# A change to a kernel

A Trainium2 kernel in raw Bass. Each change is traced through the code before it is run; then its result is given, and at the end why.

## The inputs

From the reference program:

~~~python
D_MODEL = 2048
BATCH = 1
SEQ = 256
DEPTH = 2
GRID_W = 64
CTX_LEN = 256
Q_BLOCK = 128
ROPE_THETA = 10000.0
EPS = 1e-6
ALPHA = (2 * DEPTH) ** 0.25
BETA = (8 * DEPTH) ** -0.25
N_EVEN = (DEPTH + 1) // 2
N_ODD = DEPTH // 2
CONV_WIDTH = D_MODEL // 2
CONV_SIZE = 3
MLA_HEADS = D_MODEL // 256
MLA_Q_RANK = 512
MLA_KV_RANK = 512
MLA_NOPE = 128
MLA_ROPE = 64
MLA_V = 128
MIX_EVEN = CONV_WIDTH + MLA_HEADS * MLA_V
EVEN_IN = 3 * CONV_WIDTH + MLA_Q_RANK + MLA_KV_RANK + MLA_ROPE + MIX_EVEN
GQA_HEAD_DIM = 128
GQA_HEADS = D_MODEL // GQA_HEAD_DIM
GQA_KV_HEADS = GQA_HEADS // 4
GQA_GROUP = GQA_HEADS // GQA_KV_HEADS
MIX_ODD = GQA_HEADS * GQA_HEAD_DIM
ODD_IN = MIX_ODD + 2 * GQA_KV_HEADS * GQA_HEAD_DIM + MIX_ODD
DEPTH_2 = 1
W_BRANCH = D_MODEL // 2
N_BRANCH = 3
NA_HEADS = 16
NA_HEAD_DIM = W_BRANCH // NA_HEADS
NA_WIN_H = 8
NA_WIN_W = 16
POOL_WINDOWS = (2, 4, 8, 16)
POOL_GROUPS = len(POOL_WINDOWS)
POOL_GROUP_DIM = W_BRANCH // POOL_GROUPS
RWKV_LORA = 64
def setup_inputs(seed=0):
    out = dict(first_inputs(seed))
    for name, value in second_inputs(seed + 1).items():
        if name != "x":
            out[name + "_2"] = value
    return out
def setup_inputs(seed=0):
    import zlib
    import numpy as np
    out = dict(_drawn_inputs(seed))
    spreads = {}
    factors = {'ctx': 8.0,
     'c_ctx': 4.717,
     'b_mod': 8.0,
     'a_q_norm': 8.0,
     'a_w_qb': 8.0,
     'a_kv_norm': 8.0,
     'a_w_kvb': 4.69,
     'c_w_in': 3.213,
     'c_q_norm': 8.0,
     'c_k_norm': 8.0,
     'c_w_out': 3.177,
     'norm_g_2': 3.87,
     'b_mod_2': 3.977,
     'na_rpb_2': 200.0,
     'pool_scale_2': 14.931,
     'rw_w2_2': 8.0,
     'rw_k_k_2': 128.843,
     'rw_k_a_2': 4.744,
     'rw_lnx_g_2': 64.0,
     'rw_lnx_b_2': 200.0}
    for name, (base, spread) in spreads.items():
        noise = np.random.default_rng([zlib.crc32(name.encode()), seed]).standard_normal(out[name].shape)
        drawn = base * np.exp(spread * noise) if base else spread * noise
        out[name] = jnp.asarray(drawn.astype(out[name].dtype))
    for name, factor in factors.items():
        out[name] = (out[name] * factor).astype(out[name].dtype)
    return out
~~~

## The kernel

This version passes the check below. Parts that the changes do not touch are left out, as marked.

~~~python
import math
from contextlib import ExitStack
import concourse.bass as bass
from concourse import mybir
F32 = mybir.dt.float32
ALU = mybir.AluOpType
ACT = mybir.ActivationFunctionType
AX = mybir.AxisListType.X
ds = bass.ds
P = 128
D = 2048
SEQ = 256
W = D // 2
KD = D // P
NCH = 512
DEPTH = 2
ALPHA = (2 * DEPTH) ** 0.25
EPS = 1e-6
# ... lines 19 to 21 left out
C_Q, C_K, C_V, C_GATE, C_END = 0, 2048, 2560, 3072, 5120
(H_NQ, H_NK, H_NV, H_NG, H_PU, H_PG, H_RR, H_RK, H_RV, H_RG, H_LORA, H_MERGE) = (
    [W * i for i in range(11)] + [10 * W + 128])
LAT, ALL4 = (0, 1), (0, 1, 2, 3)
# ... lines 26 to 30 left out
def all_dma(eng, pairs, sem):
    for dst, src in pairs:
        eng.dma_start(dst, src).then_inc(sem, 16)
    return 16 * len(pairs)
# ... lines 35 to 39 left out
def gemm(nc, name, act_tile, KT, segments, kmap="kp", side=None):
# ... lines 41 to 45 left out
        stage = [st.enter_context(nc.sbuf_tensor(f"{name}_o{s}", [P, 4, NCH], F32)) for s in range(2)]
        ps = [st.enter_context(nc.psum_tensor(f"{name}_ps{s}", [P, 4, NCH], F32)) for s in range(2)]
        w_loaded = [[nc.alloc_semaphore(f"{name}_w_loaded{s}{q}") for q in range(NQ)] for s in range(2)]
        products_done = [nc.alloc_semaphore(f"{name}_products_done{s}") for s in range(2)]
        evicted = [nc.alloc_semaphore(f"{name}_evicted{s}") for s in range(2)]
        stored = [nc.alloc_semaphore(f"{name}_stored{s}") for s in range(2)]
        side_programs = side(st) if side else None
        block = st.enter_context(nc.Block())
# ... lines 54 to 79 left out
        def _(sp):
            for s in range(2):
                seed(sp, *w_loaded[s], products_done[s], evicted[s], stored[s])
            def piece(seg, s, c0, n, use, tile):
                wait(sp, products_done[s], tile)
                src = seg[0].rearrange(view, p=P)
                for q in range(NQ):
                    sp.dma_start(wbuf[s][:, q * KQ:(q + 1) * KQ, :n],
                                 src[:, q * KQ:(q + 1) * KQ, ds(c0, n)]).then_inc(w_loaded[s][q], 16)
            walk(sp, piece)
# ... lines 90 to 116 left out
def turn(nc, name, ident, tiles, width, out, norm=False, scale=None, shift=None):
    KT = width // P
    NB = (KT + 3) // 4
# ... lines 120 to 126 left out
        stat = st.enter_context(nc.sbuf_tensor(f"{name}_stat", [P, 4], F32))
# ... lines 128 to 130 left out
        ready, turned, squared, rooted = [nc.alloc_semaphore(f"{name}_{s}")
                                          for s in ("ready", "turned", "squared", "rooted")]
        block = st.enter_context(nc.Block())
        per_slot, plan = [0, 0], []
        for n, (tb, terms) in enumerate(tiles):
# ... lines 136 to 157 left out
        def _(sp):
            for n, tb, terms, s, loads, count in plan:
                if n >= 2:
                    sp.wait_ge(turned, NB * (n - 1))
                all_dma(sp, loads, loaded[s])
# ... lines 163 to 188 left out
        def _(act):
            for n, tb, terms, s, loads, count in plan:
                if norm:
                    act.wait_ge(squared, n + 1)
                    act.activation(stat[:, 2:3], stat[:, 1:2], ACT.Sqrt).then_inc(rooted, 1)
                evict(act, n, tb, 1)
        @block.tensor
        def _(pe):
            per = [(NB + 1) // 2, NB // 2]
            for n, tb, terms, s, loads, count in plan:
                pe.wait_ge(ready, n + 1)
                for b in range(NB):
                    if n >= 1:
                        pe.wait_ge(read_out[b % 2], per[b % 2] * (n - 1) + b // 2 + 1)
                    for k in range(4 * b, min(KT, 4 * b + 4)):
                        mm = pe.transpose(ps[b % 4][:, (k % 4) * P:(k % 4 + 1) * P],
                                          buf[s][:, k * P:(k + 1) * P], ident)
                    mm.then_inc(turned, 1)
# ... lines 207 to 212 left out
        loaded, added, turned = [nc.alloc_semaphore(f"{name}_{s}")
                                 for s in ("loaded", "added", "turned")]
        block = st.enter_context(nc.Block())
        total = 16 * sum(len(j[0]) + len(j[1] or []) for j in jobs)
        @block.sync
        def _(sp):
            for n, (rows, plus, _out) in enumerate(jobs):
                for tile, parts in ((a[n], rows), (b[n], plus or [])):
                    r = 0
                    for src in parts:
                        sp.dma_start(tile[r:r + src.shape[0], :], src).then_inc(loaded, 16)
                        r += src.shape[0]
        @block.vector
        def _(v):
            v.wait_ge(loaded, total)
            for n, (rows, plus, _out) in enumerate(jobs):
                if plus:
                    v.tensor_tensor(a[n][:, :], a[n][:, :], b[n][:, :], ALU.add)
            v.drain()
            v.sem_inc(added, 1)
            for n, (rows, plus, o) in enumerate(jobs):
                v.wait_ge(turned, n + 1)
                v.tensor_copy(o, ps[n][:, :R[n]])
        @block.tensor
        def _(pe):
            pe.wait_ge(added, 1)
            for n in range(len(jobs)):
                pe.transpose(ps[n][:, :R[n]], a[n][:, :], ident[:R[n], :R[n]]).then_inc(turned, 1)
# ... lines 241 to 243 left out
        gate = st.enter_context(nc.sbuf_tensor(f"{name}_gate", [P, 2 * NG, D], F32))
        affine = st.enter_context(nc.sbuf_tensor(f"{name}_affine", [P, 2, D], F32))
        xb = [st.enter_context(nc.sbuf_tensor(f"{name}_x{s}", [P, D], F32)) for s in range(2)]
        yb = [st.enter_context(nc.sbuf_tensor(f"{name}_y{s}", [P, D], F32)) for s in range(2)]
        stat = st.enter_context(nc.sbuf_tensor(f"{name}_stat", [P, 8], F32))
        vec_loaded, squared, rooted, normed = [nc.alloc_semaphore(f"{name}_{s}")
                                               for s in ("vec_loaded", "squared", "rooted", "normed")]
        loaded = [nc.alloc_semaphore(f"{name}_loaded{s}") for s in range(2)]
        stored = [nc.alloc_semaphore(f"{name}_stored{s}") for s in range(2)]
        block = st.enter_context(nc.Block())
        rows = [r for pair in gates for r in pair]
        @block.sync
        def _(sp):
            for n, (x, y, dst, g) in enumerate(tiles):
                s = n % 2
                sp.wait_ge(stored[s], 16 * (n // 2))
                all_dma(sp, [(xb[s][:, :], x), (yb[s][:, :], y)], loaded[s])
                if n == 0:
                    all_dma(sp, [(gate[:, j, :], r.partition_broadcast(P)) for j, r in enumerate(rows)]
                            + [(affine[:, 0, :], gain.partition_broadcast(P))]
                            + ([(affine[:, 1, :], bias.partition_broadcast(P))] if layer_norm else []), vec_loaded)
# ... lines 265 to 295 left out
        def _(act):
            for n, (x, y, dst, g) in enumerate(tiles):
                act.wait_ge(squared, n + 1)
                act.activation(stat[:, 4:5], stat[:, 3:4], ACT.Sqrt).then_inc(rooted, 1)
                act.wait_ge(normed, n + 1)
                act.dma_start(dst, xb[n % 2][:, :]).then_inc(stored[n % 2], 16)
            for s in range(2):
                act.wait_ge(stored[s], 16 * ((len(tiles) + 1 - s) // 2))
# ... lines 304 to 310 left out
        cs = st.enter_context(nc.sbuf_tensor(f"{name}_cs", [P, 2, 2, d], F32))
        gb = st.enter_context(nc.sbuf_tensor(f"{name}_g", [P, 2, d], F32))
        stat = st.enter_context(nc.sbuf_tensor(f"{name}_stat", [P, 4, hmax], F32))
        half = st.enter_context(nc.sbuf_tensor(f"{name}_half", [P, hmax], F32))
        tables, squared, rooted, done, half_made = [nc.alloc_semaphore(f"{name}_{s}")
                                                    for s in ("tables", "squared", "rooted", "done", "half_made")]
        loaded = [nc.alloc_semaphore(f"{name}_loaded{s}") for s in range(2)]
        stored = [nc.alloc_semaphore(f"{name}_stored{s}") for s in range(2)]
        n_tables = 2 + len(gains or [])
        def load(pool, n):
            arr, H = items[n][:2]
            pool.dma_start(buf[n % 2][:, :H * d].rearrange("p (h d) -> p h d", h=H), arr).then_inc(loaded[n % 2], 16)
# ... lines 323 to 379 left out
        block = st.enter_context(nc.Block())
        block.vector(vector_program)
        block.gpsimd(gpsimd_program)
def attention(nc, name, ident, loops, heads, q_tiles, parts, q_src, k_src, v_src, dv, out,
# ... lines 384 to 395 left out
    slot = {(kind, p, h, t): 4 * b + j for b, (w, p, l) in enumerate(banks) for j, (kind, h, t) in enumerate(l)}
    with ExitStack() as st:
        def sb(n, shape):
            return st.enter_context(nc.sbuf_tensor(f"{name}_{n}", shape, F32))
# ... lines 400 to 408 left out
        stat = sb("stat", [P, 4, UN])
# ... lines 410 to 416 left out
        block = st.enter_context(nc.Block())
# ... lines 418 to 447 left out
        def _(pe):
            def body(o, i, it):
# ... lines 450 to 452 left out
                for b, (w, p, entries) in enumerate(banks):
                    for j, (kind, h, t) in enumerate(entries):
                        src = (qb if kind == "q" else kb)[h][p][:, t, :]
# ... lines 456 to 522 left out
        def _(act):
            def body(o, i, it):
                wait(act, p_turned, it * UN)
                wait(act, scaled, it * UN)
                for u in range(UN):
                    n = P * len(key_tiles[u % q_tiles])
                    wait(act, maxed, it * UN + (u + 1))
                    act.activation(prob[u][:, :n], ps[u][:, :n], ACT.Exp, bias=stat[:, 1, u:u + 1],
                                   scale=1.0 if bias else scale, accum_out=stat[:, 2, u:u + 1]).then_inc(exped, 1)
# ... lines 532 to 538 left out
        def _(pool):
            def body(o, i, it):
                for u in range(UN):
                    wait(pool, scaled, it * UN + (u + 1))
                    pool.dma_start(out(o, i, u // q_tiles, u % q_tiles), ost[u][:, :]).then_inc(stored, 16)
                pool.wait_ge(stored, it * n_store + n_store)
                pool.sem_inc(out_free, 1)
            bodies(pool, body)
def short_conv(nc, name, proj, conv_w, out):
    def make(st):
# ... lines 549 to 554 left out
        stored = [nc.alloc_semaphore(f"{name}_stored{s}") for s in range(2)]
        def load(pool, n):
            s, r = n % 2, padded_row(n)
            all_dma(pool, [(cc[s][:, j, :], proj[r + j - 1:r + j - 1 + P, W:2 * W]) for j in range(3)]
                    + [(cu[s][:, j, :], proj[r + j - 1:r + j - 1 + P, 2 * W:3 * W]) for j in range(3)]
                    + [(cb[s][:, :], proj[r:r + P, 0:W])], loaded[s])
# ... lines 561 to 587 left out
def partial_mods(nc, name, cond, jobs):
    pairs = 3 * D // NCH // 2
    def make(st):
# ... lines 591 to 594 left out
        def gpsimd_program(pool):
            seed(pool, *acc_free)
            def load(w, s, c0):
                pool.dma_start(wbuf[s][:, :, :], w.rearrange("(p k) n -> p k n", p=P)[:, :, ds(c0, NCH)]
                               ).then_inc(loaded[s], 16)
# ... lines 600 to 631 left out
def sum_mods(nc, name, jobs):
    NC = 3 * D // NCH
    with ExitStack() as st:
# ... lines 635 to 638 left out
        made, summed, copied = [nc.alloc_semaphore(f"{name}_{s}") for s in ("made", "summed", "copied")]
        loaded, stored = [[nc.alloc_semaphore(f"{name}_{n}{s}") for s in range(2)] for n in ("loaded", "stored")]
        block = st.enter_context(nc.Block())
        @block.sync
        def _(sp):
            for n, (src, dst) in enumerate(jobs):
                if n >= 2:
                    sp.wait_ge(summed, NC * (n - 1))
                sp.dma_start(part[n % 2][:, :], src).then_inc(loaded[n % 2], 16)
        @block.vector
        def _(v):
            v.memset(ones[:, :], 1.0).then_inc(made, 1)
        @block.tensor
        def _(pe):
            pe.wait_ge(made, 1)
            for n in range(len(jobs)):
                pe.wait_ge(loaded[n % 2], 16 * (n // 2 + 1))
                for c in range(NC):
                    m = n * NC + c
                    if m >= 8:
                        pe.wait_ge(copied, m - 7)
                    pe.matmul(ps[m % 8][:, :], ones[:, :], part[n % 2][:, c * NCH:(c + 1) * NCH],
                              start=True, stop=True).then_inc(summed, 1)
# ... lines 662 to 674 left out
def pooling(nc, name, proj, mix, pool_w, pool_scale, out):
    G, GD = 4, W // 4
    with ExitStack() as st:
# ... lines 678 to 683 left out
        ps = [st.enter_context(nc.psum_tensor(f"{name}_ps{b}", [P, 2, GD], F32)) for b in range(G)]
        py = [st.enter_context(nc.psum_tensor(f"{name}_py{b}", [P, 2, GD], F32)) for b in range(G)]
        loaded, pooled, copied, mapped, scaled, stored = [
            nc.alloc_semaphore(f"{name}_{s}") for s in ("loaded", "pooled", "copied", "mapped", "scaled", "stored")]
        block = st.enter_context(nc.Block())
        @block.sync
        def _(sp):
            all_dma(sp, [(u[:, t, :], proj[padded_row(t):padded_row(t) + P, H_PU:H_PG]) for t in range(2)]
                    + [(mx[:, g, :, :], mix[g].rearrange("(t p) q -> p t q", p=P)) for g in range(G)]
                    + [(pw[:, g, :, :], pool_w[g].rearrange("(t p) q -> p t q", p=P)) for g in range(G)]
                    + [(sc[:, :], pool_scale.partition_broadcast(P))], loaded)
            sp.wait_ge(scaled, G)
            n = all_dma(sp, [(out[t * P:(t + 1) * P, :], y[:, t, :]) for t in range(2)], stored)
            sp.wait_ge(stored, n)
# ... lines 698 to 714 left out
        def _(act):
            for g in range(G):
                act.wait_ge(pooled, g + 1)
                act.activation(diff[:, g, :, :], ps[g][:, :, :], ACT.Copy).then_inc(copied, 1)
        @block.vector
        def _(v):
            v.wait_ge(loaded, 16 * (3 + 2 * G))
            for g in range(G):
                v.wait_ge(mapped, g + 1)
                s = sc[:, g * GD:(g + 1) * GD].unsqueeze(1).broadcast_to([P, 2, GD])
                v.tensor_tensor(y[:, :, g * GD:(g + 1) * GD], py[g][:, :, :], s, ALU.mult).then_inc(scaled, 1)
NH, HD = 16, 64
F_A, F_B, F_K, F_BH, F_KH, F_WC, F_V, F_R = range(8)
def rwkv_mix(nc, name, proj, I, rw):
    mixed, feat = rw["mixed"], rw["feat"]
    def make(st):
        def sb(n, shape):
            return st.enter_context(nc.sbuf_tensor(f"{name}_{n}", shape, F32))
        z = [sb(f"z{j}", [P, 3, W]) for j in range(3)]
        vec, kk, stat, half = sb("vec", [P, 4, W]), sb("kk", [P, W]), sb("stat", [P, 4, NH]), sb("half", [P, NH])
        vec_loaded, loaded, squared, rooted, done, stored, half_made = [nc.alloc_semaphore(f"{name}_{s}") for s in (
            "vec_loaded", "loaded", "squared", "rooted", "done", "stored", "half_made")]
        def gpsimd_program(pool):
# ... lines 738 to 740 left out
            for n in range(4):
                r, rows = padded_row(n), slice(n * P, (n + 1) * P)
# ... lines 743 to 749 left out
                pool.tensor_tensor(stat[:, 1, :], stat[:, 0, :], half[:, :], ALU.pow).then_inc(rooted, 1)
# ... lines 751 to 755 left out
        def vector_program(v):
            v.wait_ge(vec_loaded, 64)
            for n in range(4):
# ... lines 759 to 772 left out
                v.tensor_reduce(stat[:, 0, :], z[1][:, 1, :].rearrange("p (h c) -> p h c", h=NH), AX,
                                ALU.add).then_inc(squared, 1)
                v.wait_ge(rooted, n + 1)
# ... lines 776 to 784 left out
def rwkv_features(nc, name, ident, proj, I, C, rw):
    feat, bonus = rw["feat"], rw["bonus"]
    with ExitStack() as st:
        def sb(n, shape):
            return st.enter_context(nc.sbuf_tensor(f"{name}_{n}", shape, F32))
# ... lines 790 to 798 left out
        stat = sb("stat", [P, 4, NH])
        ps = [st.enter_context(nc.psum_tensor(f"{name}_ps{b}", [P, W], F32)) for b in range(4)]
        loaded = [nc.alloc_semaphore(f"{name}_loaded{s}") for s in range(2)]
        (vec_loaded, lora_turned, lora_ready, pre_done, pre_biased, gates_ready,
         sums_done, exps_ready, feats_done) = [nc.alloc_semaphore(f"{name}_{s}") for s in (
             "vec_loaded", "lora_turned", "lora_ready", "pre_done", "pre_biased",
             "gates_ready", "sums_done", "exps_ready", "feats_done")]
        stored = [nc.alloc_semaphore(f"{name}_stored{d}") for d in range(2)]
        block = st.enter_context(nc.Block())
# ... lines 808 to 811 left out
        def wait_loaded(eng, n):
            eng.wait_ge(loaded[n % 2], 80 if n < 2 else 128)
# ... lines 814 to 816 left out
        def _(sp):
            for n in range(4):
                r = padded_row(n)
                s, rows = n % 2, slice(n * P, (n + 1) * P)
# ... lines 821 to 830 left out
        def _(v):
            v.wait_ge(vec_loaded, n_vec)
            def add_biases(step):
# ... lines 834 to 838 left out
                v.sem_inc(pre_biased, 1)
            for n in range(4):
# ... lines 841 to 844 left out
                for d in range(2):
# ... lines 846 to 883 left out
                    v.sem_inc(feats_done, 1)
        @block.tensor
        def _(pe):
            pe.wait_ge(vec_loaded, n_vec)
            for n in range(4):
                wait_loaded(pe, n)
                pe.wait_ge(exps_ready, 2 * n)
                pe.transpose(ps[2][:, 0:P], lora[n % 2][:, :], ident).then_inc(lora_turned, 1)
# ... lines 892 to 907 left out
        def _(act):
            for n in range(4):
# ... lines 910 to 913 left out
                act.sem_inc(lora_ready, 1)
                for d in range(2):
# ... lines 916 to 920 left out
                    act.sem_inc(gates_ready, 1)
                    act.wait_ge(sums_done, step + 1)
                    act.wait_ge(feats_done, step)
                    act.wait_ge(stored[d], n_stored(n, d))
                    o = outs[step % 2]
                    act.activation(ex[:, 0, :], ps[2][:, :], ACT.Exp)
                    act.activation(ex[:, 1, :], ps[3][:, :], ACT.Exp)
                    act.activation(ex[:, 2, :], ps[3][:, :], ACT.Exp, scale=-1.0)
                    act.activation(ex[:, 3, :], ps[0][:, :], ACT.Exp)
                    act.activation(o[:, F_WC, :], ps[1][:, :], ACT.Exp)
                    act.drain()
                    act.sem_inc(exps_ready, 1)
        @block.gpsimd
        def _(pool):
            for n in range(4):
                rows = slice(n * P, (n + 1) * P)
                for d in range(2):
                    pool.wait_ge(feats_done, 2 * n + d + 1)
                    o = outs[d]
                    jobs = [(feat[d, f, rows, :], o[:, f, :]) for f in range(6)]
                    if n < 2:
                        jobs.append((feat[d, F_R, rows, :], o[:, 6, :]))
                        if d == 1:
                            jobs.append((bonus[rows, :], work[:, 2, :]))
# ... lines 945 to 950 stand in the diff
        self.chunks = [(w, c * NCH, tbs, func, dst) for w, tbs, func, dst in segments
                       for c in range(w.shape[1] // NCH)]
        self.tiles = [(c, j) for c, chunk in enumerate(self.chunks) for j in range(len(chunk[2]))]
        self.first_tile = [self.tiles.index((c, 0)) for c in range(len(self.chunks))] + [len(self.tiles)]
        self.wbuf = [st.enter_context(nc.sbuf_tensor(f"{name}_w{s}", [P, KT, NCH], F32)) for s in range(2)]
        self.stage = [st.enter_context(nc.sbuf_tensor(f"{name}_o{s}", [P, NCH], F32)) for s in range(2)]
        self.ps = [st.enter_context(nc.psum_tensor(f"{name}_ps{r}", [P, NCH], F32)) for r in range(2)]
        self.w_loaded = [[nc.alloc_semaphore(f"{name}_w_loaded{s}{q}") for q in range(4)] for s in range(2)]
        self.tile_done, self.summed, self.evicted = [nc.alloc_semaphore(f"{name}_{s}")
                                                     for s in ("tile_done", "summed", "evicted")]
        self.stored = [nc.alloc_semaphore(f"{name}_stored{s}") for s in range(2)]
    def load(self, sp, c):
        w, c0 = self.chunks[c][:2]
        if c >= 2:
            sp.wait_ge(self.tile_done, self.first_tile[c - 1])
        src = w.rearrange("(k p) n -> p k n", p=P)
        for q in range(4):
            ks = slice(q * self.KQ, (q + 1) * self.KQ)
            sp.dma_start(self.wbuf[c % 2][:, ks, :], src[:, ks, c0:c0 + NCH]).then_inc(self.w_loaded[c % 2][q], 16)
    def units(self, pe):
        for t, (c, j) in enumerate(self.tiles):
            tb = self.chunks[c][2][j]
# ... lines 973 to 975 left out
            for k in range(self.KT):
                if j == 0 and k % self.KQ == 0:
                    pe.wait_ge(self.w_loaded[c % 2][k // self.KQ], 16 * (c // 2 + 1))
# ... lines 979 to 981 left out
                if k == self.KT - 1:
                    mm.then_inc(self.tile_done, 1)
                yield
    def sum_halves(self, v, t):
        if t >= 2:
            v.wait_ge(self.stored[t % 2], 16 * (t // 2))
        v.wait_ge(self.tile_done, t + 1)
        v.tensor_copy(self.stage[t % 2][:, :], self.ps[0][:, :])
        v.drain()
        v.tensor_tensor(self.stage[t % 2][:, :], self.stage[t % 2][:, :], self.ps[1][:, :], ALU.add).then_inc(self.summed, 1)
    def evict(self, act, t):
        c, j = self.tiles[t]
        w, c0, tbs, func, dst = self.chunks[c]
        act.wait_ge(self.summed, t + 1)
        act.activation(self.stage[t % 2][:, :], self.stage[t % 2][:, :], func or ACT.Copy).then_inc(self.evicted, 1)
        act.wait_ge(self.evicted, t + 1)
        act.dma_start(dst(tbs[j])[:, c0:c0 + NCH], self.stage[t % 2][:, :]).then_inc(self.stored[t % 2], 16)
    def all_stored(self, act):
        for s in range(2):
            act.wait_ge(self.stored[s], 16 * ((len(self.tiles) + 1 - s) // 2))
def rwkv_scan(nc, name, ident, C, rw, act_tile, segments):
    feat, scan = rw["feat"], rw["scan"]
    GW = HG * HD
    with ExitStack() as st:
        def sb(n, shape):
            return [st.enter_context(nc.sbuf_tensor(f"{name}_{n}{d}", shape, F32)) for d in range(2)]
# ... lines 1008 to 1018 left out
        ps = [st.enter_context(nc.psum_tensor(f"{name}_ps{d}", [P, 3, NCH], F32)) for d in range(2)]
        tables = nc.alloc_semaphore(f"{name}_tables")
        raw_loaded = [[nc.alloc_semaphore(f"{name}_raw_loaded{d}{s}") for s in range(2)] for d in range(2)]
        pe_done, dve_done, act_done, pool_done, y_stored = [
            [nc.alloc_semaphore(f"{name}_{s}{d}") for d in range(2)]
            for s in ("pe_done", "dve_done", "act_done", "pool_done", "y_stored")]
        gemm_side = Stream(nc, st, f"{name}_g", act_tile, KD, segments)
        block = st.enter_context(nc.Block())
# ... lines 1027 to 1038 left out
        sem_of = {"pe": pe_done, "dve": dve_done, "act": act_done, "pool": pool_done}
        total = {e: sum(len(stages(e, s[2])) for s in steps) for e in sem_of}
        def after(eng, d, who, g, s, stage):
            n = sum(len(stages(who, x[2])) for x in steps[:s]) + stages(who, steps[s][2]).index(stage) + 1
            eng.wait_ge(sem_of[who][d], g * total[who] + n)
# ... lines 1044 to 1065 left out
        def loaded(eng, d, g, s):
            eng.wait_ge(raw_loaded[d][s % 2], 16 * (2 * g + s // 2 + 1))
        @block.sync
        def _(sp):
            for c in chunks:
                sp.dma_start(masks[c, :, :, :], C["masks"][:, :, c, c].rearrange("d i s t -> s d i t")).then_inc(tables, 16)
                sp.dma_start(eye2[c, :], C["ident"][c, c]).then_inc(tables, 16)
            def load(n):
# ... lines 1074 to 1097 left out
        def _(pe):
# ... lines 1099 to 1101 left out
            def turned(d, g, s, lat):
# ... lines 1103 to 1111 left out
                mm.then_inc(pe_done[d], 1)
            def inner(d, o, x, y):
# ... lines 1114 to 1118 left out
            def products(d, g, s, lat):
# ... lines 1120 to 1126 left out
                mm.then_inc(pe_done[d], 1)
            def av_(d, g, s, lat):
# ... lines 1129 to 1133 left out
                mm.then_inc(pe_done[d], 1)
            def rk(d, g, s, lat):
                after(pe, d, "dve", g, s, "ak")
                inner(d, RK, 2, 3).then_inc(pe_done[d], 1)
# ... lines 1138 to 1319 left out
                        while t < tiles_by(visit_of[(g, s, "turned" if stage == "ft" else stage, d)]):
# ... lines 1321 to 1352 left out
def rwkv_readout(nc, name, rw, I, out):
    def make(st):
        def sb(n, shape):
            return [st.enter_context(nc.sbuf_tensor(f"{name}_{n}{s}", shape, F32)) for s in range(2)]
        y, y2, bo, stat = sb("y", [P, W]), sb("y2", [P, W]), sb("bonus", [P, W]), sb("stat", [P, 5, NH])
        affine = st.enter_context(nc.sbuf_tensor(f"{name}_affine", [P, 2, W], F32))
        loaded, squared, rooted, done, stored = [nc.alloc_semaphore(f"{name}_{s}") for s in (
            "loaded", "squared", "rooted", "done", "stored")]
        half = st.enter_context(nc.sbuf_tensor(f"{name}_half", [P, NH], F32))
        half_made = nc.alloc_semaphore(f"{name}_half_made")
        def gpsimd_program(pool):
# ... lines 1364 to 1370 left out
            for t in range(2):
                pool.wait_ge(squared, t + 1)
                pool.tensor_tensor(stat[t][:, 3, :], stat[t][:, 2, :], half[:, :], ALU.pow).then_inc(rooted, 1)
# ... lines 1374 to 1376 left out
        def vector_program(v):
            v.wait_ge(loaded, 16 * 8)
            for t in range(2):
                yt, zt, s = y[t][:, :], y2[t][:, :], stat[t]
# ... lines 1381 to 1393 left out
                v.tensor_scalar(s[:, 2, :], s[:, 0, :], 1.0 / HD, LNX_EPS, ALU.mult, ALU.add).then_inc(squared, 1)
                v.wait_ge(rooted, t + 1)
# ... lines 1396 to 1403 left out
                v.tensor_tensor(yt, yt, bo[t][:, :], ALU.add).then_inc(done, 1)
        return vector_program, gpsimd_program
    return make
def clear_semaphores(nc, since):
    nc.clear_and_free_semaphores(nc.allocated_since(since))
    nc.all_engine_barrier()
    return nc.snapshot_sems()
def build(nc, I, C, result, kind="Internal", upto=99):
    def dram(name, shape):
        return nc.dram_tensor(name, shape, F32, kind=kind).ap()
    mods = dram("s_mods", (3, 2, 3 * D))
    parts = dram("s_parts", (2, 2, P, 3 * D))
# ... lines 1416 to 1419 left out
    y_a = dram("s_y_a", (2 * SEQ, D))
    x_a = dram("s_x_a", (2 * SEQ, D))
    proj_c = dram("s_proj_c", (2 * SEQ, C_END))
# ... lines 1423 to 1432 left out
    def rows(a, tb):
        return a[tb * P:(tb + 1) * P, :]
    def prow(a, tb):
        return a[padded_row(tb):padded_row(tb) + P, :]
    mark = nc.snapshot_sems()
    with ExitStack() as st:
        ident_t = st.enter_context(nc.sbuf_tensor("ident", [P, P], F32))
        turned = st.enter_context(nc.sbuf_tensor("turned", [P, KD * 4 * P], F32))
        cond = st.enter_context(nc.sbuf_tensor("cond", [P, 2, KD, 2], F32))
        cols = [st.enter_context(nc.sbuf_tensor(f"cols{l}", [P, 96], F32)) for l in range(3)]
        norm_cols = st.enter_context(nc.sbuf_tensor("norm_cols", [P, 24], F32))
        ident = ident_t[:, :]
        def xt(T, base=0):
            def view(k, tb):
                a = base + k * T + (tb % (T // P)) * P
                return turned[:, a:a + P]
            return view
        with ExitStack() as s2:
            raw = s2.enter_context(nc.sbuf_tensor("cond_raw", [P, 2, 2, KD], F32))
            zero = s2.enter_context(nc.sbuf_tensor("zero", [4, 4096], F32))
            loaded, zeroed, stored = [nc.alloc_semaphore(n) for n in ("cond_loaded", "zeroed", "zeros_stored")]
            block = s2.enter_context(nc.Block())
            @block.sync
            def _(sp):
                vecs = [I["c"][0, :], I["c_ctx"], I["c_2"][0, :], I["c_ctx_2"]]
                all_dma(sp, [(raw[:, j // 2, j % 2, :], c.rearrange("(p k) -> p k", p=P)) for j, c in enumerate(vecs)]
                        + [(ident, C["ident"])], loaded)
                sp.wait_ge(zeroed, 1)
                gap = SEQ + 1
                n = all_dma(sp, [(proj_a[r:r + 1, 0:3072], zero[0:1, 0:3072]) for r in (0, gap, gap + 1, 2 * gap + 1)]
                            + [(proj_h[r:r + 1, H_RR:H_RG], zero[0:1, 0:3072]) for r in (0, gap, gap + 1, 2 * gap + 1)],
                            stored)
                sp.wait_ge(stored, n)
            @block.gpsimd
            def _(pool):
                pool.memset(zero[:, :], 0.0).then_inc(zeroed, 1)
            @block.scalar
            def _(act):
                act.wait_ge(loaded, 80)
                act.activation(cond[:, :, :, :], raw.ap().rearrange("p s c k -> p s k c"), ACT.Silu)
# ... lines 1473 to 1486 left out
                def _(v):
                    for l in layers:
                        for c in range(2):
                            sc = cols[l][:, c * 48 + KD:c * 48 + 2 * KD]
                            v.tensor_scalar(sc, sc, 1.0, None, ALU.add)
                            if l == 2:
                                v.drain()
                                v.tensor_tensor(sc, sc, norm_cols[:, 8:24], ALU.mult)
        one_plus_scale((0,))
        def col(l, part):
            def f(k, tb):
                a = (tb // 2) * 48 + part * KD + k
                return cols[l][:, a:a + 1]
            return f
        ctx_x, lat_x = I["ctx"][0], I["x"][0]
        def src0(tb):
            return rows(lat_x, tb) if tb < 2 else rows(ctx_x, tb - 2)
        turn(nc, "in_a", ident, [(tb, [(src0(tb), None)]) for tb in ALL4], D, xt(512), scale=col(0, 1), shift=col(0, 0))
        w = I["a_w_in"][0]
        gemm(nc, "gemm_a", xt(512), KD,
# ... lines 1507 to 1509 left out
             side=partial_mods(nc, "pmods", cond, [(I["w_mod"][1], 0, parts[0]), (I["w_mod_2"][0], 1, parts[1])]))
        sum_mods(nc, "smods", [(parts[l - 1, c], mods[l, c:c + 1, :]) for l in (1, 2) for c in range(2)])
        mark = clear_semaphores(nc, mark)
# ... lines 1513 to 1517 left out
        mark = clear_semaphores(nc, mark)
# ... lines 1519 to 1521 left out
             [(4 * j + tb, [(prow(proj_a, tb)[:, a:a + 512], None)]) for j, a in enumerate((A_Q, A_KV)) for tb in ALL4],
             512, latents, norm=True, scale=lambda k, tb: norm_cols[:, tb // 4 * 4 + k:tb // 4 * 4 + k + 1])
        gemm(nc, "gemm_lat", latents, 4,
             [(I["a_w_qb"][0], ALL4, None, lambda tb: rows(q_a, tb)),
              (I["a_w_kvb"][0], (4, 5, 6, 7), None, lambda tb: rows(kv_a, tb - 4))],
             side=short_conv(nc, "conv", proj_a, I["a_conv_w"][0], lambda tb: rows(mix_a, tb)[:, 0:W]))
        q_heads = q_a.rearrange("t (h c) -> t h c", h=8)
        kv_heads = kv_a.rearrange("t (h c) -> t h c", h=8)
        alone(nc, rotate_heads(nc, "rope_a",
                     [(q_heads[tb * P:(tb + 1) * P, :, 128:192], 8, 64, tb, None) for tb in LAT]
                     + [(prow(proj_a, tb)[:, A_ROPE:A_GATE].unsqueeze(1), 1, 64, tb, None) for tb in LAT],
                     (C["rope64"][0], C["rope64"][1])))
        def tiled(a):
            return a.rearrange("(t p) c -> p t c", p=P)
        def k_src_a(o, i, h, p):
            if p == 0:
                return [(0, tiled(kv_a[:, ds(i * 256, 128)]))]
            return [(2 * s, tiled(proj_a[s * (SEQ + 2) + 1:s * (SEQ + 2) + 1 + SEQ, A_ROPE:A_GATE])) for s in range(2)]
        attention(nc, "att_a", ident, (1, 8), 1, 4, (128, 64),
                  lambda o, i, h, p: [(0, tiled(q_a[:, ds(i * 192 + 128 * p, (128, 64)[p])]))],
                  k_src_a, lambda o, i, h: [(0, tiled(kv_a[:, ds(i * 256 + 128, 128)]))], 128,
                  lambda o, i, h, t: mix_a[t * P:(t + 1) * P, ds(i * 128 + W, 128)],
                  192 ** -0.5, key_tiles=[ALL4, ALL4, (2, 3), (2, 3)])
# ... lines 1545 to 1562 stand in the diff
              [(0, 16, 0), (16, 20, 1)]) for tb in LAT]
# ... lines 1564 to 1570 stand in the diff
                  lambda o, i, h: [(0, tiled(proj_c[:, ds(o * 128 + C_V, 128)]))], 128,
                  lambda o, i, h, t: mix_c[t * P:(t + 1) * P, ds(o * 512 + i * 256 + h * 128, 128)],
                  128 ** -0.5, shared_k=True)
        turn(nc, "mix_c", ident, [(tb, [(rows(mix_c, tb), rows(proj_c, tb)[:, C_GATE:C_END])]) for tb in LAT], D, xt(256))
        gemm(nc, "gemm_co", xt(256), KD, [(I["c_w_out"][0], LAT, None, lambda tb: rows(y_c, tb))])
        add_and_norm(nc, "norm_c", [(rows(x_a, tb), rows(y_c, tb), rows(x_c, tb), 0) for tb in LAT],
                     [(mods[1, 0, 2 * D:], I["b_mod"][1, 2 * D:])], I["ln_g"][1], I["ln_b"][1], ALPHA, True)
        if upto < 4:
            return
        mark = clear_semaphores(nc, mark)
        def src2(tb):
            return rows(x_c, tb) if tb < 2 else rows(I["ctx_2"][0], tb - 2)
        turn(nc, "in_h", ident, [(tb, [(src2(tb), None)]) for tb in ALL4], D, xt(512), norm=True,
             scale=col(2, 1), shift=col(2, 0))
        w = I["w_in_2"][0]
        def proj_h_segments(ranges):
            return [(w[:, a:b], tbs, f, lambda tb, a=a, b=b: prow(proj_h, tb)[:, a:b]) for a, b, tbs, f in ranges]
        gemm(nc, "gemm_h", xt(512), KD, proj_h_segments([(H_RR, H_RK, LAT, None), (H_RK, H_RG, ALL4, None),
                                                         (H_LORA, H_MERGE, ALL4, None)]))
        gemm(nc, "gemm_hq", xt(512), KD, proj_h_segments([(H_NQ, H_NK, LAT, None), (H_NK, H_NG, ALL4, None),
                                                          (H_PU, H_PG, LAT, None)]),
             side=rwkv_mix(nc, "rmix", proj_h, I, rw))
# ... lines 1593 to 1603 left out
        mark = clear_semaphores(nc, mark)
# ... lines 1605 to 1615 left out
        mark = clear_semaphores(nc, mark)
# ... lines 1617 to 1638 left out
def constants(np):
# ... lines 1640 to 1652 left out
    col = t % 64
# ... lines 1654 to 1665 left out
    before, upto = i[:, None] < i[None, :], i[:, None] <= i[None, :]
# ... lines 1667 to 1679 left out
def kernel(**inputs):
# ... lines 1681 to 1684 left out
    arrays, I, C = {}, {}, {}
    for name in _INS:
        arrays[f"in_{name}"] = np.ascontiguousarray(inputs[name])
        I[name] = nc.dram_tensor(f"in_{name}", arrays[f"in_{name}"].shape, F32, kind="ExternalInput").ap()
# ... lines 1689 to 1691 left out
    row, col = t // 64, t % 64
# ... lines 1693 to 1702 left out
~~~

## The check

Each version is built for the chip and then run in the instruction-level simulator with its race detector on. The run must end, and the outputs must be finite and agree with the reference within bounds. A version can fail by a data race, a semaphore race, a deadlock, NaN or inf, wrong values, a read of memory that it has not written, or a refusal by the build. The simulator fills memory that was never written with NaN and refuses most reads of bytes that still belong to an earlier tile.

## Change 1, to the kernel above

~~~diff
--- before.py
+++ after.py
@@ -945,6 +945,247 @@
                     all_dma(pool, jobs, stored[d])
             for d in range(2):
                 pool.wait_ge(stored[d], n_stored(4, d))
+class Ring:
+    def __init__(self, nc, st, name, jobs, n_banks):
+        self.jobs = jobs
+        self.NB = n_banks
+        self.tiles = [(n, j) for n, job in enumerate(jobs) for j in range(len(job[1]))]
+        self.first = [self.tiles.index((n, 0)) for n in range(len(jobs))] + [len(self.tiles)]
+        self.slot = [st.enter_context(nc.sbuf_tensor(f"{name}_w{s}", [P, KD // 4, NCH], F32)) for s in range(8)]
+        self.bank = [st.enter_context(nc.psum_tensor(f"{name}_ps{b}", [P, NCH], F32)) for b in range(n_banks)]
+        self.w_loaded = [nc.alloc_semaphore(f"{name}_w_loaded{s}") for s in range(8)]
+        self.quarter_read, self.tile_done = [nc.alloc_semaphore(f"{name}_{s}") for s in ("quarter_read", "tile_done")]
+    def load(self, sp, n):
+        src = self.jobs[n][0].rearrange("(k p) n -> p k n", p=P)
+        kq = src.shape[1] // 4
+        for q in range(4):
+            if n >= 2 and q < 3:
+                sp.wait_ge(self.quarter_read, 3 * (n - 2) + q + 1)
+            elif n >= 2:
+                sp.wait_ge(self.tile_done, self.first[n - 1])
+            s = 4 * (n % 2) + q
+            sp.dma_start(self.slot[s][:, :kq, :src.shape[2]], src[:, q * kq:(q + 1) * kq, :]).then_inc(self.w_loaded[s], 16)
+    def multiply(self, pe, n):
+        w, tbs, act_tile = self.jobs[n]
+        width, KT = w.shape[1], w.shape[0] // P
+        kq = KT // 4
+        for q in range(4):
+            s = 4 * (n % 2) + q
+            pe.wait_ge(self.w_loaded[s], 16 * (n // 2 + 1))
+            for j, tb in enumerate(tbs):
+                out = self.out(self.first[n] + j)
+                for k in range(kq):
+                    mm = pe.matmul(out, act_tile(q * kq + k, tb), self.slot[s][:, k, :width],
+                                   start=(q == 0 and k == 0), stop=(q == 3 and k == kq - 1))
+                if q == 3:
+                    mm.then_inc(self.tile_done, 1)
+                elif j == len(tbs) - 1:
+                    mm.then_inc(self.quarter_read, 1)
+    def out(self, t):
+        return self.bank[t % self.NB][:, :self.jobs[self.tiles[t][0]][0].shape[1]]
+def out_norm_project(nc, name, ident, mixed, turned_in, w_out, x_src, x_dst, gate_rows, gate_bias, gain, bias,
+                     scale, shift, projections):
+    with ExitStack() as st:
+        def sb(n, shape):
+            return st.enter_context(nc.sbuf_tensor(f"{name}_{n}", shape, F32))
+        inner, ALL = turned_in[:, 0:D], (0, 1, 2, 3)
+        def inner_tile(k, tb):
+            a = k * 512 + tb * P
+            return turned_in[:, a:a + P]
+        jobs = [(w_out[:, c * NCH:(c + 1) * NCH], tbs, mixed) for tbs in (LAT, (2, 3)) for c in range(4)]
+        jobs += [(w, tbs, inner_tile) for w, tbs, dst in projections]
+        g = Ring(nc, st, f"{name}_g", jobs, 4)
+        z = [sb(f"z{n}", [P, D]) for n in range(3)]
+        gate, affine = sb("gate", [P, 2, D]), sb("affine", [P, 2, D])
+        gated = [sb(f"gated{n}", [P, NCH]) for n in range(2)]
+        stat, stage = [sb(f"stat{tb}", [P, 16]) for tb in range(4)], [sb(f"stage{n}", [P, NCH]) for n in range(4)]
+        tp = [st.enter_context(nc.psum_tensor(f"{name}_tp{b}", [P, NCH], F32)) for b in range(4)]
+        (pe_done, dve_done, act_done, vec_loaded, gate_made, centred, squared, varied, rooted, turned) = [
+            nc.alloc_semaphore(f"{name}_{s}") for s in (
+                "pe_done", "dve_done", "act_done", "vec_loaded", "gate_made", "centred", "squared", "varied", "rooted", "turned")]
+        x_loaded, x_stored = [[nc.alloc_semaphore(f"{name}_{s}{n}") for n in range(4)] for s in ("x_loaded", "x_stored")]
+        stored = [nc.alloc_semaphore(f"{name}_stored{n}") for n in range(4)]
+        block = st.enter_context(nc.Block())
+        def tiles_of(n):
+            return range(g.first[n], g.first[n + 1])
+        order = []
+        def job(n):
+            order.append(("mul", n))
+            order.extend(("sum" if n < 8 else "copy", t) for t in tiles_of(n))
+        for n in range(4):
+            job(n)
+        order += [("norm", 0), ("norm", 1)]
+        job(4)
+        order.append(("turn", 0))
+        job(5)
+        order.append(("turn", 1))
+        job(6)
+        job(7)
+        order += [("norm", 2), ("norm", 3)]
+        late = [n for n in range(8, len(jobs)) if jobs[n][1] != LAT]
+        early = [n for n in range(8, len(jobs)) if jobs[n][1] == LAT]
+        assert early + late == list(range(8, len(jobs)))
+        for i, n in enumerate(early):
+            job(n)
+            if i == 1:
+                order.append(("turn", 2))
+            if i == 2:
+                order.append(("turn", 3))
+        for n in late:
+            job(n)
+        parts = {"mul": ("pe",), "sum": ("dve",), "copy": ("act",), "norm": ("dve",), "turn": ("dve", "act")}
+        place, count = {}, {"pe": 0, "dve": 0, "act": 0}
+        for item in order:
+            for who in parts[item[0]]:
+                count[who] += 1
+                place[who, item] = count[who]
+        sem_of = {"pe": pe_done, "dve": dve_done, "act": act_done}
+        def after(eng, who, *item):
+            eng.wait_ge(sem_of[who], place[who, item])
+        taker = {t: (("dve", "sum") if n < 8 else ("act", "copy")) for t, (n, j) in enumerate(g.tiles)}
+        turns = [item[1] for item in order if item[0] == "turn"]
+        norms = [item[1] for item in order if item[0] == "norm"]
+        def zt(tb):
+            return z[tb % 3]
+        @block.sync
+        def _(sp):
+            for n in range(len(jobs)):
+                g.load(sp, n)
+        @block.tensor
+        def _(pe):
+            def mul(n):
+                for t in tiles_of(n):
+                    if t >= g.NB:
+                        who, what = taker[t - g.NB]
+                        after(pe, who, what, t - g.NB)
+                if n >= 8:
+                    for tb in jobs[n][1]:
+                        after(pe, "dve", "turn", tb)
+                        after(pe, "act", "turn", tb)
+                g.multiply(pe, n)
+            def turn(tb):
+                after(pe, "dve", "norm", tb)
+                i = turns.index(tb)
+                if i:
+                    after(pe, "dve", "turn", turns[i - 1])
+                    after(pe, "act", "turn", turns[i - 1])
+                for b in range(4):
+                    for k in range(4 * b, 4 * b + 4):
+                        mm = pe.transpose(tp[b][:, (k % 4) * P:(k % 4 + 1) * P], zt(tb)[:, k * P:(k + 1) * P], ident)
+                    mm.then_inc(turned, 1)
+            for item in order:
+                if item[0] == "mul":
+                    mul(item[1])
+                elif item[0] == "turn":
+                    turn(item[1])
+        @block.vector
+        def _(v):
+            v.wait_ge(vec_loaded, 16 * 5)
+            for c in range(2):
+                v.tensor_tensor(gate[:, c, :], gate[:, c, :], inner, ALU.add)
+            v.drain()
+            v.sem_inc(gate_made, 1)
+            def sum_(t):
+                n, j = g.tiles[t]
+                tb, c = jobs[n][1][j], n % 4
+                cols = slice(c * NCH, (c + 1) * NCH)
+                if c == 0:
+                    v.wait_ge(x_loaded[tb], 16)
+                v.wait_ge(g.tile_done, t + 1)
+                v.tensor_tensor(gated[t % 2][:, :], g.out(t), gate[:, tb // 2, cols], ALU.mult)
+                v.drain()
+                v.scalar_tensor_tensor(zt(tb)[:, cols], zt(tb)[:, cols], ALPHA, gated[t % 2][:, :], ALU.mult, ALU.add,
+                                       accum_out=stat[tb][:, c:c + 1]).then_inc(dve_done, 1)
+            def norm(tb):
+                s, n = stat[tb], norms.index(tb)
+                v.drain()
+                v.tensor_reduce(s[:, 4:5], s[:, 0:4], AX, ALU.add)
+                v.drain()
+                v.tensor_scalar(s[:, 5:6], s[:, 4:5], -1.0 / D, None, ALU.mult).then_inc(centred, 1)
+                v.wait_ge(squared, n + 1)
+                v.tensor_reduce(s[:, 6:7], s[:, 8:12], AX, ALU.add)
+                v.drain()
+                v.tensor_scalar(s[:, 7:8], s[:, 6:7], 1.0 / D, EPS, ALU.mult, ALU.add).then_inc(varied, 1)
+                v.wait_ge(rooted, n + 1)
+                v.reciprocal(s[:, 13:14], s[:, 12:13])
+                v.scalar_tensor_tensor(zt(tb)[:, :], zt(tb)[:, :], s[:, 5:6], affine[:, 0, :], ALU.add, ALU.mult)
+                v.drain()
+                v.scalar_tensor_tensor(zt(tb)[:, :], zt(tb)[:, :], s[:, 13:14], affine[:, 1, :], ALU.mult,
+                                       ALU.add).then_inc(dve_done, 1)
+            def turn(tb):
+                for b in (0, 2):
+                    v.wait_ge(turned, 4 * turns.index(tb) + b + 1)
+                    for k in range(4 * b, 4 * b + 4):
+                        last = v.tensor_scalar(inner_tile(k, tb), tp[b][:, (k % 4) * P:(k % 4 + 1) * P],
+                                               scale(k, tb), shift(k, tb), ALU.mult, ALU.add)
+                last.then_inc(dve_done, 1)
+            for item in order:
+                if item[0] == "sum":
+                    sum_(item[1])
+                elif item[0] == "norm":
+                    norm(item[1])
+                elif item[0] == "turn":
+                    turn(item[1])
+        @block.scalar
+        def _(act):
+            all_dma(act, [(gate[:, c, :], gate_rows[c].partition_broadcast(P)) for c in range(2)]
+                    + [(inner, gate_bias.partition_broadcast(P)), (affine[:, 0, :], gain.partition_broadcast(P)),
+                       (affine[:, 1, :], bias.partition_broadcast(P))], vec_loaded)
+            copied = 0
+            def norm(tb):
+                s, n = stat[tb], norms.index(tb)
+                act.wait_ge(centred, n + 1)
+                for c in range(4):
+                    act.activation(stage[c][:, :], zt(tb)[:, c * NCH:(c + 1) * NCH], ACT.Square, bias=s[:, 5:6],
+                                   accum_out=s[:, 8 + c:9 + c])
+                act.drain()
+                act.sem_inc(squared, 1)
+                act.wait_ge(varied, n + 1)
+                act.activation(s[:, 12:13], s[:, 7:8], ACT.Sqrt).then_inc(rooted, 1)
+            def turn(tb):
+                if turns.index(tb) == 0:
+                    act.wait_ge(gate_made, 1)
+                for b in (1, 3):
+                    act.wait_ge(turned, 4 * turns.index(tb) + b + 1)
+                    for k in range(4 * b, 4 * b + 4):
+                        last = act.activation(inner_tile(k, tb), tp[b][:, (k % 4) * P:(k % 4 + 1) * P], ACT.Identity,
+                                              bias=shift(k, tb), scale=scale(k, tb))
+                last.then_inc(act_done, 1)
+            def copy(t, i):
+                n, j = g.tiles[t]
+                w, tbs, dst = projections[n - 8]
+                if i >= 4:
+                    act.wait_ge(stored[i % 4], 16 * (i // 4))
+                act.wait_ge(g.tile_done, t + 1)
+                act.activation(stage[i % 4][:, :w.shape[1]], g.out(t), ACT.Copy).then_inc(act_done, 1)
+                after(act, "act", "copy", t)
+                act.dma_start(dst(tbs[j]), stage[i % 4][:, :w.shape[1]]).then_inc(stored[i % 4], 16)
+            for item in order:
+                if item[0] == "norm":
+                    norm(item[1])
+                elif item[0] == "turn":
+                    turn(item[1])
+                elif item[0] == "copy":
+                    copy(item[1], copied)
+                    copied += 1
+            for s in range(4):
+                act.wait_ge(stored[s], 16 * ((copied + 3 - s) // 4))
+        @block.gpsimd
+        def _(pool):
+            def load(tb):
+                pool.dma_start(zt(tb)[:, :], x_src(tb)).then_inc(x_loaded[tb], 16)
+            for tb in range(3):
+                load(tb)
+            for tb in norms:
+                after(pool, "dve", "norm", tb)
+                pool.dma_start(x_dst(tb), zt(tb)[:, :]).then_inc(x_stored[tb], 16)
+                if tb == 0:
+                    pool.wait_ge(x_stored[0], 16)
+                    after(pool, "dve", "turn", 0)
+                    after(pool, "act", "turn", 0)
+                    load(3)
+            for tb in range(4):
+                pool.wait_ge(x_stored[tb], 16)
 class Stream:
     def __init__(self, nc, st, name, act_tile, KT, segments):
         self.name, self.act_tile, self.KT, self.KQ = name, act_tile, KT, KT // 4
@@ -1545,18 +1786,23 @@
         if upto < 2:
             return
         turn(nc, "mix_a", ident, [(tb, [(rows(mix_a, tb), prow(proj_a, tb)[:, A_GATE:A_END])]) for tb in ALL4], D, xt(512))
-        gemm(nc, "gemm_ao", xt(512), KD, [(I["a_w_out"][0], ALL4, None, lambda tb: rows(y_a, tb))])
-        add_and_norm(nc, "norm_a", [(src0(tb), rows(y_a, tb), rows(x_a, tb), tb // 2) for tb in ALL4],
-                     [(mods[0, c, 2 * D:], I["b_mod"][0, 2 * D:]) for c in range(2)],
-                     I["ln_g"][0], I["ln_b"][0], ALPHA, True)
+        mark = clear_semaphores(nc, mark)
+        layer_c = ExitStack()
+        turned_c = layer_c.enter_context(nc.sbuf_tensor("turned_c", [P, KD * 4 * P], F32))
+        def xc(k, tb):
+            return turned_c[:, k * 512 + tb * P:k * 512 + (tb + 1) * P]
+        w = I["c_w_in"][0]
+        out_norm_project(nc, "out_a", ident, xt(512), turned_c, I["a_w_out"][0], src0, lambda tb: rows(x_a, tb),
+                         [mods[0, c, 2 * D:] for c in range(2)], I["b_mod"][0, 2 * D:], I["ln_g"][0], I["ln_b"][0],
+                         col(1, 1), col(1, 0),
+                         [(w[:, a:a + NCH], tbs, lambda tb, a=a: rows(proj_c, tb)[:, a:a + NCH])
+                          for tbs, cs in ((LAT, range(C_K, C_GATE, NCH)), (LAT, range(C_Q, C_K, NCH)), ((2, 3), range(C_K, C_GATE, NCH)))
+                          for a in cs])
         if upto < 2.5:
             return
         mark = clear_semaphores(nc, mark)
-        turn(nc, "in_c", ident, [(tb, [(rows(x_a, tb), None)]) for tb in ALL4], D, xt(512), scale=col(1, 1), shift=col(1, 0))
-        w = I["c_w_in"][0]
         def proj_c_segments(ranges):
             return [(w[:, a:b], tbs, f, lambda tb, a=a, b=b: rows(proj_c, tb)[:, a:b]) for a, b, tbs, f in ranges]
-        gemm(nc, "gemm_c", xt(512), KD, proj_c_segments([(C_K, C_GATE, ALL4, None), (C_Q, C_K, LAT, None)]))
         rope = rotate_heads(
             nc, "rope_c",
             [(rows(proj_c, tb)[:, C_Q:C_V].rearrange("t (h c) -> t h c", h=20), 20, 128, tb,
@@ -1564,7 +1810,8 @@
             + [(rows(proj_c, tb)[:, C_K:C_V].rearrange("t (h c) -> t h c", h=4), 4, 128, None,
                 [(0, 4, 1)]) for tb in (2, 3)],
             (C["rope128"][0], C["rope128"][1]), [I["c_q_norm"][0], I["c_k_norm"][0]])
-        gemm(nc, "gemm_cg", xt(512), KD, proj_c_segments([(C_GATE, C_END, LAT, ACT.Silu)]), side=rope)
+        gemm(nc, "gemm_cg", xc, KD, proj_c_segments([(C_GATE, C_END, LAT, ACT.Silu)]), side=rope)
+        layer_c.close()
         attention(nc, "att_c", ident, (4, 2), 2, 2, (128,),
                   lambda o, i, h, p: [(0, tiled(proj_c[0:SEQ, ds(o * 512 + i * 256 + h * 128, 128)]))],
                   lambda o, i, h, p: [(0, tiled(proj_c[:, ds(o * 128 + C_K, 128)]))],
~~~

### Trace

**Step 1. The hunks in order.**
- Hunk 1 adds `Ring`: eight weight slots, `n_banks` PSUM banks, and semaphores `w_loaded[8]`, `quarter_read`, `tile_done`.
- Hunk 1 also adds `out_norm_project`: `z[3]`, `gate`, `affine`, `gated[2]`, `stat[4]`, `stage[4]`, four `tp` banks, a static `order` list, and programs on all five engines.
- Hunk 2 removes `gemm_ao`, `norm_a`, `in_c` and `gemm_c`. It adds a semaphore clear, `turned_c`, the view `xc` and the call `out_a`.
- Hunk 3 makes `gemm_cg` read `xc`, then closes `layer_c`.

**Step 2. Space.** Outer: `turned` 32 KiB, `ident` 0.5 KiB, `cond`, `cols` and `norm_cols` about 1.5 KiB. New: `turned_c` 32, slots 8 × 4·512·4 B = 64, `z` 24, `gate` 16, `affine` 16, `gated` 4, `stage` 8, `stat` 0.25 KiB. The sum is about 198 KiB against roughly 208 usable, so it fits. PSUM holds 4 ring banks and 4 `tp` banks of 2 KiB each, exactly 8. `gemm_cg` grows by 32 KiB to 144 KiB plus `ident`, `cond`, `cols`, `norm_cols` and the rope buffers; some of those lines are left out, so that total cannot be formed.

**Step 3. Job numbering.** Jobs 0..3 are LAT (tiles t=0..7) and jobs 4..7 are (2,3) (t=8..15). `projections` gives two K/V chunks and four Q chunks on LAT, jobs 8..13 (t=16..27), then two on (2,3), jobs 14 and 15 (t=28..31). `early` = 8..13 and `late` = 14, 15, so the assert holds.

**Step 4. Ring refill.** Can slot 0 be overwritten while job 0 reads it? `load(2)` with q=0 waits `quarter_read >= 1`, raised by the last matmul of job 0's quarter 0. With q=3 it waits `tile_done >= first[1]` = 2, both tiles of job 0. For n=15, q=2 the wait is 3·13+3 = 42, which is job 13's third quarter. Matmuls complete in program order, so these counts cover all earlier readers. `w_loaded[s]` has one DMA in flight at a time, because each refill waits on a matmul that itself waited for the earlier load. This part is ordered.

**Step 5. Accumulation.** Job 0 interleaves tiles 0 and 1 over quarters, each with `start` at q=0, k=0. They sit in banks 0 and 1, so one start's clearing of bits does not reach the other. Before job 2, `after(pe, "dve", "sum", 0)` and the same for 1 free banks 0 and 1.

**Step 6. Gate setup.** `inner` holds the gate bias first and the turned rows later. DVE waits `vec_loaded >= 80` for five DMAs, adds, drains and raises `gate_made`. ACT's first turn waits for that; DVE's own turn follows the drain. The overwrite is ordered.

**Step 7. Tiles 0..7 and the first norms.** `sum_(0)` has tb=0, c=0 and waits `x_loaded[0] >= 16`. The pool issues `load(0)`, `load(1)`, `load(2)` with no wait, so all three arrive. The drain stands between the `gated` write and its read. In `norm(0)`, a drain precedes the reduce over `s[:, 0:4]`; `centred` goes to ACT, `squared` comes back after ACT's drain, then `varied`, `rooted`. `s[:, 13:14]` is written before a drain and read after it. ACT has nothing earlier in `order` that blocks it. After the two norms `dve_done` is 8+2 = 10.

**Step 8. Who loads x for row block 3?** `zt(3)` is `z[0]`, shared with block 0. The only load is in the pool, under `if tb == 0:`

`pool.wait_ge(x_stored[0], 16)`
`after(pool, "dve", "turn", 0)`
`after(pool, "act", "turn", 0)`
`load(3)`

So `x_loaded[3]` rises only after DVE and ACT have both done turn 0. That protects `z[0]` from being overwritten before PE has transposed it. Whether the first consumer comes later than turn 0 must be read from `order`.

**Step 9. The order around job 4.** The lines are `order += [("norm", 0), ("norm", 1)]`, then `job(4)`, then `order.append(("turn", 0))`. `job(4)` appends `("mul", 4)`, `("sum", 8)`, `("sum", 9)`. The DVE sequence is thus sum 0..7, norm 0, norm 1, sum 8, sum 9, turn 0. The places are sum 8 = 11, sum 9 = 12, turn 0 = 13.

For t=8: `n, j = (4, 0)`, tb=2, c=0, wait `x_loaded[2] >= 16`. Met; `dve_done` becomes 11.

For t=9: `n, j = (4, 1)`, tb = `jobs[4][1][1]` = 3, c = 4 % 4 = 0. The branch `if c == 0: v.wait_ge(x_loaded[tb], 16)` waits on `x_loaded[3]`.

**Step 10. Does anything break the cycle?** The pool stands at `dve_done >= 13`. DVE has reached 11 and stands in sum 9, before turn 0 in its own program. The vector program walks `order` strictly, and its queue is FIFO. No other line increments `x_loaded[3]`, and no other engine increments `dve_done`. PE can run job 4, transpose block 0 into `tp` (norm 0 is done) and start job 5. ACT can finish its half of turn 0. Neither supplies the missing DVE turn. The cycle DVE sum 9 → `load(3)` → DVE turn 0 → DVE sum 9 closes on every timing.

**Step 11. Remaining places.** The end counts for `stored` are 16 copies, four per stage buffer, and `(16+3-s)//4` is 4 for each s, which agrees. `xc` uses the same k·512 + tb·128 layout as `inner_tile`. Operands are legal: GpSimd touches only SBUF and DRAM, and each DVE op reads one PSUM tensor. `layer_c.close()` comes after `gemm_cg`, its last printed reader.

**Step 12. Weighing.** No race is found before sum 9 on the printed lines. The open risk is the unseen rope space in `gemm_cg`, which would be a build refusal, but nothing shown supports it. The certain fault is the circular wait: block 3's first sum is placed ahead of turn 0, while its x load waits for turn 0. The forecast is that the run never ends, with DVE on `x_loaded[3]` and the pool on `dve_done`.

Verdict before the run: it deadlocks (chance of passing: 3 in 100).

### Result

The version deadlocked.

~~~text
DeadlockException: Deadlock detected!
simulate(): machine quiescent with 18 timeline(s) still parked — deadlock:
  core 0 I-3559: parked on SemWait { wait: SyncWait { sync_type: semaphore, id: 108, ant_name: Some("out_a_g_quarter_read"), wait_mode: sem_ge_imm, wait_value: Some(19), wait_reg: None }, receive_overhead_ns: 0 }
  core 0 I-3867: parked on SemWait { wait: SyncWait { sync_type: semaphore, id: 111, ant_name: Some("out_a_dve_done"), wait_mode: sem_ge_imm, wait_value: Some(13), wait_reg: None }, receive_overhead_ns: 12 }
  core 0 I-4407: parked on SemWait { wait: SyncWait { sync_type: semaphore, id: 123, ant_name: Some("out_a_x_loaded3"), wait_mode: sem_ge_imm, wait_value: Some(16), wait_reg: None }, receive_overhead_ns: 11 }
  core 0 I-4538: parked on SemWait { wait: SyncWait { sync_type: semaphore, id: 119, ant_name: Some("out_a_turned"), wait_mode: sem_ge_imm, wait_value: Some(6), wait_reg: None }, receive_overhead_ns: 8 }
[cut]
~~~

## Trying a fix

Steps 8 to 10 found this. I-4407 is DVE's sum 9 on `x_loaded3`; `quarter_read` 19 is SP's `load(8)`, behind it. The cut hides most waits. `load(3)` needs only `x_stored[0]` and PE's four transposes of `z[0]`, so wait `turned` 4; job 4 keeps its place.

~~~diff
--- before.py
+++ after.py
@@ -1182,6 +1182,5 @@
                 if tb == 0:
                     pool.wait_ge(x_stored[0], 16)
-                    after(pool, "dve", "turn", 0)
-                    after(pool, "act", "turn", 0)
+                    pool.wait_ge(turned, 4)
                     load(3)
             for tb in range(4):
~~~

PE's turn 0 follows job 4 and needs norm 0, neither of which needs sum 9, so the cycle opens. The fourth `turned` increment follows all reads of `z[0]` by PE; the x store is awaited separately, and later increments come in order from PE. No space is added. The remaining risk is a fault after sum 9 that the deadlock hid, such as the turn halves signalling without a drain, or the unseen rope space. Chance of passing: 84 in 100.

The patched version passed the check.

The run confirms the cure: the early release of `z[0]` ends the deadlock and no hidden fault showed; the patched version was not run on a chip. Job 4's place and the three buffers stay, and nothing is given up. "PE's four transposes" is false: turn 0 makes 16, and `turned` rises once per four. "the unseen rope space" was no longer a risk, since the failing version had already been built and simulated. By the code, placing turn 0 ahead of `job(4)` would open the cycle too; that was not tried.

## Why change 1 failed

A reload must not wait for work that can only come after the first consumer of the reloaded data, whether by the order of one engine's program or through other engines' waits. Before the change the norm had its own call and block, and its sync engine reloaded a buffer after `sp.wait_ge(stored[s], 16 * (n // 2))`, a store that needed no later turn. By the code a chip would hang too: these are semaphore waits in in-order programs, and no timing satisfies them.

The trace in hindsight. The forecast was right, and steps 9 and 10 decided it. Step 8 could have added that the reload waited for more than `z[0]` needed: DVE and ACT read `tp` in turn 0, not `z[0]`. One side remark is false: step 11 says "each DVE op reads one PSUM tensor", but the operations in `norm` read none, so the true bound is at most one. Step 2's 144 KiB for `gemm_cg` rests on a left-out weight buffer. Its sum for `out_a` recounts to about 198 KiB. The failing version was built and ran to its deadlock, which settles the doubt about the rope space. The pass of the patched version supports step 12's finding of no race in the simulator only.

To carry over. When a fused kernel shares a buffer between row blocks and delays the reload until some engine's step, follow what that step needs, back through its own engine's program and through its waits on other engines, and check that no wait for the reloaded data is among it.
